# A change to a kernel

A Trainium2 kernel in Tile for eight cores. Each change is traced through the code before it is run; then its result is given, and at the end why.

## The inputs

From the reference program:

~~~python
D_MODEL = 1024
BATCH = 1
SEQ = 1024
DEPTH = 1
N_MIXERS = 2
N_HGRN = (DEPTH + N_MIXERS - 1) // N_MIXERS
N_CONV = DEPTH // N_MIXERS
HGRN_EXPAND = 128
HGRN_HEADS = D_MODEL // HGRN_EXPAND
HGRN_DK = HGRN_EXPAND
HGRN_FDIM = HGRN_HEADS * HGRN_DK
HGRN_DV = D_MODEL // HGRN_HEADS
HGRN_CHUNK = 64
CONV_WIDTH = 31
FFN_CONV_WIDTH = 3
D_FF = 2816
N_MOD = 6
EPS = 1e-6
kernel_name = "hybrid_hgrn2_conformer_convffn_adaln"
_drawn_inputs = setup_float32
def setup_float32(seed: int = 0) -> dict:
    key = jax.random.key(0)
    ks = jax.random.split(key, 24)
    D, F = D_MODEL, D_FF
    nrm = lambda k, shape, s: jax.random.normal(k, shape, jnp.float32) * s
    return {
        "x": nrm(ks[0], (BATCH, SEQ, D), 1.0),
        "c": nrm(ks[1], (BATCH, D), 1.0),
        "ada_w": nrm(ks[2], (DEPTH, D, N_MOD * D), 0.5 * D ** -0.5),
        "ada_b": nrm(ks[3], (DEPTH, N_MOD * D), 0.02),
        "pre_mix_g": 1.0 + nrm(ks[4], (DEPTH, D), 0.02),
        "post_mix_g": 1.0 + nrm(ks[5], (DEPTH, D), 0.02),
        "pre_ffn_g": 1.0 + nrm(ks[6], (DEPTH, D), 0.02),
        "post_ffn_g": 1.0 + nrm(ks[7], (DEPTH, D), 0.02),
        "hgrn_w_in": nrm(ks[8], (N_HGRN, D, 2 * HGRN_FDIM + 2 * D), D ** -0.5),
        "hgrn_lb_logits": nrm(ks[9], (DEPTH + 1, HGRN_FDIM), 1.0),
        "hgrn_gnorm_g": 1.0 + nrm(ks[10], (N_HGRN, HGRN_DV), 0.02),
        "hgrn_w_out": nrm(ks[11], (N_HGRN, D, D), D ** -0.5),
        "conv_w_in": nrm(ks[12], (N_CONV, D, 2 * D), D ** -0.5),
        "conv_b_in": nrm(ks[13], (N_CONV, 2 * D), 0.02),
        "conv_dw_w": nrm(ks[14], (N_CONV, CONV_WIDTH, D), CONV_WIDTH ** -0.5),
        "conv_dw_b": nrm(ks[15], (N_CONV, D), 0.02),
        "conv_ln_g": 1.0 + nrm(ks[16], (N_CONV, D), 0.02),
        "conv_ln_b": nrm(ks[17], (N_CONV, D), 0.02),
        "conv_w_out": nrm(ks[18], (N_CONV, D, D), D ** -0.5),
        "conv_b_out": nrm(ks[19], (N_CONV, D), 0.02),
        "ffn_w_up": nrm(ks[20], (DEPTH, D, 2 * F), D ** -0.5),
        "ffn_dw_w": nrm(ks[21], (DEPTH, FFN_CONV_WIDTH, 2 * F), FFN_CONV_WIDTH ** -0.5),
        "ffn_dw_b": nrm(ks[22], (DEPTH, 2 * F), 0.02),
        "ffn_w_down": nrm(ks[23], (DEPTH, F, D), F ** -0.5),
    }
def setup_float32(seed=0):
    import zlib
    import numpy as np
    out = dict(_drawn_inputs(seed))
    spreads = {}
    factors = {'pre_mix_g': 7.453,
     'post_mix_g': 8.0,
     'pre_ffn_g': 20.739,
     'post_ffn_g': 34.09,
     'hgrn_gnorm_g': 8.0,
     'ffn_dw_b': 21.505}
    for name, (base, spread) in spreads.items():
        noise = np.random.default_rng([zlib.crc32(name.encode()), seed]).standard_normal(out[name].shape)
        drawn = base * np.exp(spread * noise) if base else spread * noise
        out[name] = __import__('jax').numpy.asarray(drawn.astype(out[name].dtype))
    for name, factor in factors.items():
        out[name] = (out[name] * factor).astype(out[name].dtype)
    return out
def setup_inputs():
    return {k: jnp.asarray(v).astype(jnp.bfloat16) for k, v in setup_float32(0).items()}
~~~

## The kernel

This version passes the check below. Lines that stand in the diff are not repeated here, as marked.

~~~python
from concourse import mybir
import concourse.bass as bass
dt = mybir.dt
BF, F32 = dt.bfloat16, dt.float32
ACT = mybir.ActivationFunctionType
ALU = mybir.AluOpType
EPS = 1e-6
GROUP = [list(range(8))]
def input_shard_spec():
    return {}
def bc(ap, axis, n):
    ap = ap.unsqueeze(axis)
    shape = list(ap.shape)
    shape[axis] = n
    return ap.to_broadcast(shape)
def kernel(tc, ins, outs):
    nc = tc.nc
    v, s, g, t, sp = nc.vector, nc.scalar, nc.gpsimd, nc.tensor, nc.sync
    x = ins["x"][0]
    ada = ins["ada_w"][0]
    w_in = ins["hgrn_w_in"][0]
    wu_d = ins["ffn_w_up"][0]
    wd_d = ins["ffn_w_down"][0]
    out = outs[0][0]
    act = s.activation
    pid = sp.partition_id()
    pid_v = v.partition_id()
    P = tc.sbuf_pool(name="P", bufs=1)
    p = P.__enter__()
    PS = tc.psum_pool(name="PS", bufs=1)
    ps = PS.__enter__()
# ... lines 32 to 38 stand in the diff
                d.ins,
                dma_chain[-depth].ins.name,
                mybir.DependencyInfo(mybir.DependencyClass.Sync, mybir.DependencyReason.DATA),
# ... lines 42 to 79 stand in the diff
        sp.dma_start(
            out=w4[:, :, n, :],
            in_=w_in[:, bass.ds(pid * 128 + n * 1024, 128)].rearrange("(k p) c -> p k c", p=128),
# ... lines 83 to 190 stand in the diff
                junk = m.tile([128, 1024], BF, name="junk", bufs=2)
                if b == 0:
                    act(junk[:], xt[:, b, :], ACT.Square, accum_out=ssx[:, 2 * i + b : 2 * i + b + 1])
                else:
# ... lines 195 to 206 stand in the diff
                for b in range(4):
                    t.transpose(tp[:, kk, b * 128 : (b + 1) * 128], xns[b][:, (k0 + kk) * 128 : (k0 + kk + 1) * 128], ident[:])
            for kk in range(2):
# ... lines 210 to 300 stand in the diff
            bc(amask[:].bitcast(dt.uint16), 1, 4),
            at[:].rearrange("p m c j l -> p m (c j l)"),
        )
        kvs = []
        for half in range(2):
            kv = ps.tile([128, 4, 128], F32, name="kv", tag="kv", bufs=2)
            rows_ = slice(half * 64, half * 64 + 64)
            for b in range(4):
                t.matmul(kv[:, b, :], keT[rows_, b, :], vt[rows_, 4 * h + b, :], start=True, stop=True)
            kvs.append(kv)
        for q4 in range(2):
            gi = 2 * h + q4
            for c in range(4):
                cc_ = 4 * q4 + c
                kvc = kvs[cc_ % 2][:, cc_ // 2, :]
                cur = S32[gi][:, c, :]
                if gi == 0 and c == 0:
# ... lines 318 to 325 stand in the diff
                c = 8 * h + 2 * b + half
# ... lines 327 to 342 stand in the diff
            rso[:].rearrange("p (b l) -> p b l", l=128),
        )
        if h == 0:
# ... lines 346 to 361 stand in the diff
        for q in range(4):
            t.matmul(bp[:, q, :], bc(A3[:, hh * 4 + q], 1, 128), identf[:], start=True, stop=True)
        v.tensor_copy(Brow[:, hh * 512 : (hh + 1) * 512], bp[:].rearrange("p q c -> p (q c)"))
    xT = p.tile([128, 8, 130], BF, name="xT")
    xp = ps.tile([128, 8, 128], BF, name="xp", tag="tp", bufs=2)
    for k in range(8):
        t.transpose(xp[:, k, :], xo[:, k * 128 : (k + 1) * 128], ident[:])
    s.copy(xT[:, :, 2:130], xp[:])
    xhp = ps.tile([128, 8, 16], BF, name="xhp", tag="ms")
    for k in range(8):
        t.transpose(xhp[:, k, :], xh[:, k * 128 : (k + 1) * 128], ident[0:16, 0:16])
    xhs = p.tile([128, 8, 18], BF, name="xhs")
    v.memset(xhs[:, :, 0:2], 0.0)
    v.tensor_copy(xhs[:, :, 2:18], xhp[:])
    v.tensor_copy(xT[:, :, 0:2], xhs[:, :, bass.ds(pid_v * 2, 2)])
    hm = p.tile([128, 2], BF, name="hm")
    v.tensor_copy(hm[:], hmask[:, bass.ds(pid_v * 128, 2)])
    oR = p.tile([128, 8, 130], BF, name="oR")
    with tc.collective(replica_groups=GROUP, shared_outs=[oR[:]], sems=1, stream="a2a") as cc:
        (r_,) = cc.sems
        n = cc.remote_dma_broadcast_einops(oR[:], send[:], remote_sem=r_, rearrange="R p S f -> S p R f")
        cc.wait_inc(r_, n, acquire=[oR[:]])
    M.__exit__(None, None, None)
    PS.__exit__(None, None, None)
    L = tc.sbuf_pool(name="L", bufs=1, reuse_waits="tile")
    l = L.__enter__()
# ... lines 388 to 402 stand in the diff
            mm = 3 * q + i
# ... lines 404 to 482 stand in the diff
    L.__exit__(None, None, None)
    P.__exit__(None, None, None)
~~~

## The check

Each version is built for the chip and then run in the instruction-level simulator with its race detector on. The run must end, and the outputs must be finite and agree with the reference within bounds. A version can fail by a data race, a semaphore race, a deadlock, NaN or inf, wrong values, a read of memory that it has not written, or a refusal by the build. The simulator fills memory that was never written with NaN and refuses most reads of bytes that still belong to an earlier tile. Tile gives a tile its slot at its first write; tiles of one tag take their slots in the order in which the code first writes them, while other ready work may be reordered; a deadlock over slots is found when the kernel is built.

## Change 1, to the kernel above

~~~diff
--- before.py
+++ after.py
@@ -32,7 +32,7 @@
     M = tc.sbuf_pool(name="M", bufs=1)
     m = M.__enter__()
     dma_chain = []
-    def wload(dst, src, depth=3):
+    def wload(dst, src, depth=2):
         d = sp.dma_start(out=dst, in_=src)
         if len(dma_chain) >= depth:
             tc.add_manual_dep(
@@ -42,38 +42,34 @@
                 reason="throttle",
             )
         dma_chain.append(d)
-    crow = p.tile([8, 128], BF, name="crow")
-    sp.dma_start(out=crow[:], in_=ins["c"][0].rearrange("(k p) -> k p", p=128))
-    ada1 = m.tile([128, 8, 2, 128], BF, name="ada1")
-    for j in range(2):
-        sp.dma_start(
-            out=ada1[:, :, j, :],
-            in_=ada[:, bass.ds(pid * 128 + j * 1024, 128)].rearrange("(k p) c -> p k c", p=128),
+    def after(inst, prev):
+        tc.add_manual_dep(
+            inst.ins,
+            prev.ins.name,
+            mybir.DependencyInfo(mybir.DependencyClass.NoSync, mybir.DependencyReason.DATA),
+            reason="order",
         )
-    rowA = p.tile([128, 128], BF, name="rowA")
-    rowB = p.tile([128, 128], BF, name="rowB")
-    g.memset(rowA[:], 0.0)
-    g.memset(rowB[:], 0.0)
-    def rows(dst, lo, src):
+        return inst
+    NLE = "natural_log_exp_and_others"
+    tab0 = s.preload_act_table_set(NLE)
+    crow = p.tile([1, 128], BF, name="crow")
+    sp.dma_start(out=crow[:], in_=ins["c"][0][bass.ds(pid * 128, 128)].unsqueeze(0))
+    adaA = m.tile([128, 2048], BF, name="adaA")
+    sp.dma_start(out=adaA[:], in_=ada[bass.ds(pid * 128, 128), 0:2048])
+    adaB = m.tile([128, 4096], BF, name="adaB")
+    rowA = p.tile([112, 128], BF, name="rowA")
+    rowB = p.tile([88, 128], BF, name="rowB")
+    rowC = p.tile([59, 128], BF, name="rowC")
+    dww = ins["ffn_dw_w"][0]
+    def rows(dst, lo, src, eng):
         n = src.shape[0] // 128
-        s.dma_start(out=dst[lo : lo + n, :], in_=src.rearrange("(k p) -> k p", p=128))
-    a_rows = [(0, "pre_mix_g"), (8, "post_mix_g"), (16, "pre_ffn_g"), (24, "post_ffn_g"), (32, "ffn_dw_b")]
-    dww = ins["ffn_dw_w"][0]
-    sp.dma_start(
-        out=rowB[88:94, :],
-        in_=ins["ada_b"][0].rearrange("(j c) -> j c", c=1024)[:, bass.ds(pid * 128, 128)],
-    )
-    for lo, nm in a_rows:
-        rows(rowA, lo, ins[nm][0])
-    rows(rowA, 76, dww[2])
-    rows(rowA, 120, ins["hgrn_gnorm_g"][0])
-    sp.dma_start(out=rowA[121:123, :], in_=ins["hgrn_lb_logits"][:, bass.ds(pid * 128, 128)])
-    rows(rowB, 0, dww[0])
-    rows(rowB, 44, dww[1])
+        eng.dma_start(out=dst[lo : lo + n, :], in_=src.rearrange("(k p) -> k p", p=128))
+    rows(rowC, 0, ins["ada_b"][0], s)
+    rows(rowC, 48, ins["pre_mix_g"][0], s)
+    w4 = m.tile([128, 8, 4, 128], BF, name="w4")
     xb = []
-    w4 = m.tile([128, 8, 4, 128], BF, name="w4")
     def load_x(i):
-        xt = m.tile([128, 2, 1024], BF, name="xt", bufs=3)
+        xt = m.tile([128, 2, 1024], BF, name="xt", bufs=4)
         sp.dma_start(out=xt[:], in_=x[i * 256 : (i + 1) * 256, :].rearrange("(b p) d -> p b d", p=128))
         xb.append(xt)
     def load_w4(n):
@@ -83,108 +79,117 @@
         )
     load_x(0)
     load_x(1)
+    sp.dma_start(out=rowC[57:59, :], in_=ins["hgrn_lb_logits"][:, bass.ds(pid * 128, 128)])
     load_w4(1)
+    load_x(2)
+    load_x(3)
     load_w4(0)
     load_w4(2)
     load_w4(3)
-    load_x(2)
-    load_x(3)
-    ada2 = m.tile([128, 8, 4, 128], BF, name="ada2")
-    for j in range(4):
-        sp.dma_start(
-            out=ada2[:, :, j, :],
-            in_=ada[:, bass.ds(pid * 128 + (j + 2) * 1024, 128)].rearrange("(k p) c -> p k c", p=128),
-        )
+    sp.dma_start(out=adaB[:], in_=ada[bass.ds(pid * 128, 128), 2048:6144])
     xo = m.tile([128, 1024], BF, name="xo")
     sp.dma_start(out=xo[:], in_=x[bass.ds(pid * 128, 128), :])
+    hT = m.tile([128, 8, 1024], BF, name="hT")
+    ident = p.tile([128, 128], BF, name="ident")
+    v.memset(ident[:], 1.0)
+    g.affine_select(out=ident[:], in_=ident[:], pattern=[[-1, 128]], compare_op=ALU.is_equal, fill=0.0, base=0, channel_multiplier=1)
+    epst = p.tile([128, 1], F32, name="epst")
+    v.memset(epst[:], EPS)
+    rows(rowC, 56, ins["hgrn_gnorm_g"][0], g)
     xh = m.tile([16, 1024], BF, name="xh")
-    for b in range(8):
-        s.dma_start(out=xh[2 * b : 2 * b + 2, :], in_=x[b * 128 + 126 : b * 128 + 128, :])
+    g.dma_start(out=xh[:], in_=x.rearrange("(b t) d -> b t d", t=128)[:, 126:128, :])
+    rows(rowA, 0, ins["post_mix_g"][0], g)
+    rows(rowA, 8, ins["pre_ffn_g"][0], g)
+    rows(rowA, 16, ins["post_ffn_g"][0], g)
+    rows(rowA, 24, ins["ffn_dw_b"][0], g)
+    rows(rowA, 68, dww[2], g)
+    rows(rowB, 0, dww[0], g)
+    rows(rowB, 44, dww[1], g)
     wo = p.tile([128, 8, 1024], BF, name="wo", tag="wo")
     for k in range(0, 8, 2):
         wload(wo[:, k : k + 2, :], ins["hgrn_w_out"][0, k * 128 : (k + 2) * 128, :].rearrange("(k p) c -> p k c", p=128))
     wu0 = p.tile([128, 8, 2, 1408], BF, name="wu0")
-    for k in range(8):
-        for ab in range(2):
-            wload(wu0[:, k, ab, :], wu_d[k * 128 : (k + 1) * 128, ab * 2816 : ab * 2816 + 1408])
-    ident = p.tile([128, 128], BF, name="ident")
-    v.memset(ident[:], 1.0)
-    g.affine_select(out=ident[:], in_=ident[:], pattern=[[-1, 128]], compare_op=ALU.is_equal, fill=0.0, base=0, channel_multiplier=1)
-    identf = p.tile([128, 128], F32, name="identf")
-    v.tensor_copy(identf[:], ident[:])
-    ones = p.tile([128, 128], BF, name="ones")
-    v.memset(ones[:], 1.0)
-    amask = m.tile([128, 128], BF, name="amask")
-    v.memset(amask[:], 1.0)
-    g.affine_select(out=amask[:], in_=amask[:], pattern=[[1, 128]], compare_op=ALU.is_ge, fill=0.0, base=0, channel_multiplier=-1)
-    g.affine_select(out=amask[:, 64:128], in_=amask[:, 64:128], pattern=[[0, 64]], compare_op=ALU.is_ge, fill=0.0, base=-64, channel_multiplier=1)
-    smask = m.tile([128, 512], F32, name="smask")
-    g.memset(smask[:], 1.0)
-    g.memset(smask[:].rearrange("p (c l) -> p c l", l=64)[:, :, 0:1], 0.0)
-    hmask = p.tile([128, 1024], BF, name="hmask")
-    g.memset(hmask[:], 1.0)
-    g.memset(hmask[:, 0:2], 0.0)
-    epst = p.tile([128, 1], F32, name="epst")
-    v.memset(epst[:], EPS)
-    atm = [m.tile([128, 4, 128], BF, name=f"atm{h}") for h in range(2)]
-    kis = [[m.tile([128, 8, 64], BF, name=f"ki{h}_{i}") for i in range(1, 4)] for h in range(2)]
-    for h in range(2):
-        g.memset(atm[h][:], 0.0)
-        for i in range(2):
-            g.memset(kis[h][i][:], 0.0)
-    send = m.tile([128, 8, 130], BF, name="send")
-    g.memset(send[:, 0, 0:2], 0.0)
-    cps = ps.tile([128, 8], BF, name="cps", tag="ms")
-    t.transpose(cps[:], crow[:], ident[0:8, 0:8])
-    cT = p.tile([128, 8], F32, name="cT")
-    v.tensor_copy(cT[:], cps[:])
-    ce = p.tile([128, 8], F32, name="ce")
-    act(ce[:], cT[:], ACT.Exp, scale=-1.0)
+    CG = [(0, 256), (256, 512), (512, 768), (768, 1024), (1024, 1408)]
+    def load_wu(w, base):
+        for lo, hi in CG:
+            for ab in range(2):
+                c0_ = ab * 2816 + base
+                wload(w[:, :, ab, lo:hi], wu_d[:, c0_ + lo : c0_ + hi].rearrange("(k p) c -> p k c", p=128))
+    load_wu(wu0, 0)
+    one1 = p.tile([1, 1], BF, name="one1")
+    v.memset(one1[:], 1.0)
+    cps = ps.tile([128, 1], F32, name="cps", tag="ms")
+    t.matmul(cps[:], crow[:], one1[:], start=True, stop=True)
+    cT = p.tile([128, 2], F32, name="cT")
+    v.tensor_copy(cT[:, 0:1], cps[:])
+    v.tensor_scalar(cT[:, 1:2], cps[:], -80.0, None, ALU.max)
+    ce = p.tile([128, 1], F32, name="ce")
+    after(act(ce[:], cT[:, 1:2], ACT.Exp, scale=-1.0), tab0)
     v.tensor_scalar(ce[:], ce[:], 1.0, None, ALU.add)
     v.reciprocal(ce[:], ce[:])
-    cond = p.tile([128, 8], BF, name="cond")
-    v.tensor_mul(cond[:], cT[:], ce[:])
-    pA = p.tile([128, 128], F32, name="pA")
-    pB = p.tile([128, 128], F32, name="pB")
-    for src, dst in ((rowB, pB), (rowA, pA)):
-        tp = ps.tile([128, 128], BF, name="rps", tag="ms")
-        t.transpose(tp[:], src[:], ident[:])
-        v.tensor_copy(dst[:], tp[:])
+    cond = p.tile([128, 1], BF, name="cond")
+    v.tensor_mul(cond[:], cT[:, 0:1], ce[:])
+    pC = p.tile([128, 59], F32, name="pC")
     def matvec(adat, nj, off, name):
         mp = ps.tile([128, nj], F32, name=name + "ps", tag="ms")
         for j in range(nj):
-            for k in range(8):
-                t.matmul(mp[:, j : j + 1], adat[:, k, j, :], cond[:, k : k + 1], start=(k == 0), stop=(k == 7))
+            t.matmul(mp[:, j : j + 1], adat[:, j * 128 : (j + 1) * 128], cond[:], start=True, stop=True)
         mine = p.tile([128, nj], F32, name=name)
-        v.tensor_add(mine[:], mp[:], pB[:, 88 + off : 88 + off + nj])
+        v.tensor_copy(mine[:], mp[:])
         every = p.tile([128, 8, nj], F32, name=name + "e")
         with tc.collective(replica_groups=GROUP, shared_outs=[every[:]], sems=1, stream=name) as cc:
             (r,) = cc.sems
             n = cc.remote_dma_broadcast_einops(every[:], mine[:], remote_sem=r, repeat="R p f -> S p R f")
             cc.wait_inc(r, n, acquire=[every[:]])
-        return every
-    ev1 = matvec(ada1, 2, 0, "mod1")
+        mod = p.tile([128, nj], F32, name=name + "s")
+        v.tensor_reduce(mod[:], every[:].rearrange("p r j -> p j r"), mybir.AxisListType.X, ALU.add)
+        v.tensor_add(mod[:], mod[:], pC[:, off : off + nj])
+        return mod
+    tpc = ps.tile([128, 59], BF, name="tpc", tag="ms")
+    t.transpose(tpc[:], rowC[:], ident[0:59, 0:59])
+    v.tensor_copy(pC[:], tpc[:])
+    mod1 = matvec(adaA, 16, 0, "mod1")
     G1 = p.tile([128, 8], F32, name="G1")
-    sh1 = ev1[:, :, 0]
-    v.tensor_scalar(G1[:], ev1[:, :, 1], 1.0, None, ALU.add)
-    v.tensor_mul(G1[:], G1[:], pA[:, 0:8])
-    sh1c = p.tile([128, 8], F32, name="sh1c")
-    v.tensor_copy(sh1c[:], sh1)
+    v.scalar_tensor_tensor(G1[:], mod1[:, 8:16], 1.0, pC[:, 48:56], ALU.add, ALU.mult)
+    amask = m.tile([128, 128], BF, name="amask")
+    smask = m.tile([128, 512], F32, name="smask")
+    atm = [m.tile([128, 4, 128], BF, name=f"atm{h}") for h in range(2)]
+    kis = [[m.tile([128, 8, 64], BF, name=f"ki{h}_{i}") for i in range(1, 4)] for h in range(2)]
+    send = m.tile([128, 8, 130], BF, name="send")
+    g.memset(amask[:], 1.0)
+    g.affine_select(out=amask[:], in_=amask[:], pattern=[[1, 128]], compare_op=ALU.is_ge, fill=0.0, base=0, channel_multiplier=-1)
+    g.affine_select(out=amask[:, 64:128], in_=amask[:, 64:128], pattern=[[0, 64]], compare_op=ALU.is_ge, fill=0.0, base=-64, channel_multiplier=1)
+    g.memset(smask[:], 1.0)
+    g.memset(smask[:].rearrange("p (c l) -> p c l", l=64)[:, :, 0:1], 0.0)
+    for h in range(2):
+        g.memset(atm[h][:], 0.0)
+        for i in range(2):
+            g.memset(kis[h][i][:], 0.0)
+    g.memset(send[:, 0, 0:2], 0.0)
+    ones = p.tile([128, 128], BF, name="ones")
+    g.memset(ones[:], 1.0)
+    identf = p.tile([128, 128], F32, name="identf")
+    g.tensor_copy(identf[:], ident[:])
+    hmask = p.tile([128, 1024], BF, name="hmask")
+    g.memset(hmask[:], 1.0)
+    g.memset(hmask[:, 0:2], 0.0)
     lb = p.tile([128, 4], F32, name="lb")
-    v.tensor_sub(lb[:, 0:1], pA[:, 122:123], pA[:, 121:122])
+    v.tensor_sub(lb[:, 0:1], pC[:, 58:59], pC[:, 57:58])
+    v.tensor_scalar(lb[:, 0:1], lb[:, 0:1], 80.0, None, ALU.min)
     act(lb[:, 0:1], lb[:, 0:1], ACT.Exp)
     v.tensor_scalar(lb[:, 0:1], lb[:, 0:1], 1.0, None, ALU.add)
     v.reciprocal(lb[:, 0:1], lb[:, 0:1])
+    v.tensor_scalar(lb[:, 0:1], lb[:, 0:1], 4.54e-5, None, ALU.max)
     v.tensor_scalar(lb[:, 1:2], lb[:, 0:1], -0.5, 0.5, ALU.mult, ALU.add)
     v.tensor_scalar(lb[:, 2:3], lb[:, 0:1], 0.5, 0.5, ALU.mult, ALU.add)
     v.tensor_scalar(lb[:, 3:4], lb[:, 1:2], -1.0, None, ALU.mult)
     c1, c0, c1n = lb[:, 1:2], lb[:, 2:3], lb[:, 3:4]
-    gn = pA[:, 120:121]
-    hT = m.tile([128, 8, 1024], BF, name="hT")
+    gn = p.tile([128, 1], F32, name="gn")
+    v.tensor_scalar(gn[:], pC[:, 56:57], 0.25, None, ALU.mult)
     ssx = m.tile([128, 8], F32, name="ssx")
     rsx = m.tile([128, 8], F32, name="rsx")
+    lastexp = None
     for h in range(2):
-        xns = []
         for i in (2 * h, 2 * h + 1):
             xt = xb[i]
             for b in range(2):
@@ -195,12 +200,17 @@
                     v.scalar_tensor_tensor(
                         junk[:], xt[:, b, :], 1.0, xt[:, b, :], ALU.mult, ALU.mult, accum_out=ssx[:, 2 * i + b : 2 * i + b + 1]
                     )
-            c = slice(2 * i, 2 * i + 2)
-            act(rsx[:, c], ssx[:, c], ACT.Ln, bias=epst[:], scale=1.0 / 1024)
-            act(rsx[:, c], rsx[:, c], ACT.Exp, scale=-0.5)
+        c = slice(4 * h, 4 * h + 4)
+        lnx = act(rsx[:, c], ssx[:, c], ACT.Ln, bias=epst[:], scale=1.0 / 1024)
+        if h == 0:
+            after(lnx, tab0)
+        lastexp = act(rsx[:, c], rsx[:, c], ACT.Exp, scale=-0.5)
+    for h in range(2):
+        xns = []
+        for i in (2 * h, 2 * h + 1):
             for b in range(2):
-                v.tensor_scalar(xt[:, b, :], xt[:, b, :], rsx[:, 2 * i + b : 2 * i + b + 1], None, ALU.mult)
-                xns.append(xt[:, b, :])
+                v.tensor_scalar(xb[i][:, b, :], xb[i][:, b, :], rsx[:, 2 * i + b : 2 * i + b + 1], None, ALU.mult)
+                xns.append(xb[i][:, b, :])
         for k0 in range(0, 8, 2):
             tp = ps.tile([128, 2, 512], BF, name="tp", tag="tp", bufs=2)
             for kk in range(2):
@@ -210,91 +220,100 @@
                 k = k0 + kk
                 dst = hT[:, k, h * 512 : (h + 1) * 512]
                 if kk == 0:
-                    v.tensor_scalar(dst, tp[:, kk, :], G1[:, k : k + 1], sh1c[:, k : k + 1], ALU.mult, ALU.add)
+                    v.tensor_scalar(dst, tp[:, kk, :], G1[:, k : k + 1], mod1[:, k : k + 1], ALU.mult, ALU.add)
                 else:
-                    act(dst, tp[:, kk, :], ACT.Identity, scale=G1[:, k : k + 1], bias=sh1c[:, k : k + 1])
+                    act(dst, tp[:, kk, :], ACT.Identity, scale=G1[:, k : k + 1], bias=mod1[:, k : k + 1])
     vt = m.tile([128, 8, 128], BF, name="vt")
     S32 = [m.tile([128, 4, 128], F32, name=f"S32_{i}", bufs=1) for i in range(4)]
     S16 = [m.tile([128, 4, 128], BF, name=f"S16_{i}", bufs=1) for i in range(4)]
+    def proj(n, h):
+        pp = ps.tile([128, 512], F32, name="pj", tag="pj", bufs=2)
+        for k in range(8):
+            t.matmul(pp[:], w4[:, k, n, :], hT[:, k, h * 512 : (h + 1) * 512], start=(k == 0), stop=(k == 7))
+        return pp
+    def tl(name, dty=BF, shape=(128, 512)):
+        return m.tile(list(shape), dty, name=name, bufs=2)
+    th, lf, kk_, b_, e, qs, gs = [], [], [], [], [], [], []
     for h in range(2):
-        cols = slice(h * 512, (h + 1) * 512)
-        def proj(n):
-            pp = ps.tile([128, 512], F32, name="pj", tag="pj", bufs=2)
-            for k in range(8):
-                t.matmul(pp[:], w4[:, k, n, :], hT[:, k, cols], start=(k == 0), stop=(k == 7))
-            return pp
-        pf = proj(1)
-        th = m.tile([128, 512], F32, name="th", bufs=2)
-        act(th[:], pf[:], ACT.Tanh, scale=0.5)
-        pq = proj(0)
-        qs = m.tile([128, 512], BF, name="qs", bufs=2)
-        act(qs[:], pq[:], ACT.Silu)
-        pg = proj(3)
-        gs = m.tile([128, 512], BF, name="gs", bufs=2)
-        act(gs[:], pg[:], ACT.Silu)
+        pf = proj(1, h)
+        th.append(tl("th", F32))
+        a_ = act(th[h][:], pf[:], ACT.Tanh, scale=0.5)
+        if h == 0:
+            after(a_, lastexp)
+    tab1 = after(s.preload_act_table_set(NLE), a_)
+    for h in range(2):
+        lf.append(tl("lf", F32))
+        lnf = after(act(lf[h][:], th[h][:], ACT.Ln, scale=c1, bias=c0), tab1)
+    for h in range(2):
+        pq = proj(0, h)
+        thq = tl("thq", F32)
+        after(act(thq[:], pq[:], ACT.Tanh, scale=0.5), lnf)
+        qs.append(tl("qs"))
+        v.scalar_tensor_tensor(qs[h][:], thq[:], 1.0, pq[:], ALU.add, ALU.mult)
+    def vproj(h):
         pv = ps.tile([128, 4, 128], F32, name="pv", tag="pj", bufs=2)
         for b in range(4):
             for k in range(8):
                 t.matmul(pv[:, b, :], hT[:, k, h * 512 + b * 128 : h * 512 + (b + 1) * 128], w4[:, k, 2, :], start=(k == 0), stop=(k == 7))
-        v.tensor_copy(vt[:, 4 * h : 4 * h + 4, :], pv[:])
-        lf = m.tile([128, 512], F32, name="lf", bufs=2)
-        act(lf[:], th[:], ACT.Ln, scale=c1, bias=c0)
-        kk_ = m.tile([128, 512], BF, name="kk", bufs=2)
-        v.tensor_scalar(kk_[:], th[:], c1n, c1, ALU.mult, ALU.add)
-        b_ = m.tile([128, 512], F32, name="bcum", bufs=2)
-        v.tensor_tensor_scan(b_[:], smask[:], lf[:], 0.0, ALU.mult, ALU.add)
+        s.copy(vt[:, 4 * h : 4 * h + 4, :], pv[:])
+    lastg = []
+    def gproj(h):
+        pg = proj(3, h)
+        thg = tl("thq", F32)
+        lastg.append(after(act(thg[:], pg[:], ACT.Tanh, scale=0.5), lnf))
+        gs.append(tl("gs"))
+        v.scalar_tensor_tensor(gs[h][:], thg[:], 1.0, pg[:], ALU.add, ALU.mult)
+    qt, kt, kend, qi, E = [], [], [], [], []
+    offs = {1: 0, 2: 2, 3: 5}
+    def decay(h):
+        kk_.append(tl("kk"))
+        v.tensor_scalar(kk_[h][:], th[h][:], c1n, c1, ALU.mult, ALU.add)
+        b_ = tl("bcum", F32)
+        v.tensor_tensor_scan(b_[:], smask[:], lf[h][:], 0.0, ALU.mult, ALU.add)
         b4 = b_[:].rearrange("p (c j l) -> p c j l", j=4, l=16)
+        b16 = b_[:].rearrange("p (c l) -> p c l", l=16)
         r = b4[:, :, :, 7]
-        e = m.tile([128, 512], F32, name="e", bufs=2)
-        v.tensor_sub(
-            e[:].rearrange("p (c l) -> p c l", l=16),
-            b_[:].rearrange("p (c l) -> p c l", l=16),
-            bc(b_[:].rearrange("p (c l) -> p c l", l=16)[:, :, 7], 2, 16),
-        )
-        v.tensor_scalar(e[:], e[:], 80.0, -80.0, ALU.min, ALU.max)
-        qe = m.tile([128, 512], BF, name="qe", bufs=2)
-        ke_ = m.tile([128, 512], BF, name="ke", bufs=2)
+        e = tl("lf", F32)
+        v.tensor_sub(e[:].rearrange("p (c l) -> p c l", l=16), b16, bc(b16[:, :, 7], 2, 16))
+        X = tl("X", F32, (128, 8, 18))
+        for i in (1, 2, 3):
+            g.tensor_sub(X[:, :, offs[i] : offs[i] + i + 1], bc(r[:, :, i], 2, i + 1), r[:, :, 0 : i + 1])
+        g.tensor_copy(X[:, :, 9:13], r)
+        g.tensor_sub(X[:, :, 13:17], bc(b4[:, :, 3, 15], 2, 4), r)
+        g.tensor_copy(X[:, :, 17], b4[:, :, 3, 15])
+        qe, ke_ = tl("qe"), tl("ke")
+        act(ke_[:], e[:], ACT.Exp, scale=-1.0)
+        E.append(tl("E", F32, (128, 8, 18)))
+        act(E[h][:], X[:], ACT.Exp)
         act(qe[:], e[:], ACT.Exp)
-        act(ke_[:], e[:], ACT.Exp, scale=-1.0)
-        X = m.tile([128, 8, 18], F32, name="X", bufs=2)
-        off = 0
-        offs = {}
-        for i in (1, 2, 3):
-            v.tensor_sub(X[:, :, off : off + i + 1], bc(r[:, :, i], 2, i + 1), r[:, :, 0 : i + 1])
-            offs[i] = off
-            off += i + 1
-        v.tensor_copy(X[:, :, 9:13], r)
-        v.tensor_sub(X[:, :, 13:17], bc(b4[:, :, 3, 15], 2, 4), r)
-        v.tensor_copy(X[:, :, 17], b4[:, :, 3, 15])
-        E = m.tile([128, 8, 18], F32, name="E", bufs=2)
-        act(E[:], X[:], ACT.Exp)
-        qt = m.tile([128, 512], BF, name="qt", bufs=2)
-        kt = m.tile([128, 512], BF, name="kt", bufs=2)
-        v.tensor_mul(qt[:], qs[:], qe[:])
-        v.tensor_mul(kt[:], kk_[:], ke_[:])
-        kt4 = kt[:].rearrange("p (c j l) -> p c j l", j=4, l=16)
-        qt4 = qt[:].rearrange("p (c j l) -> p c j l", j=4, l=16)
-        kend = m.tile([128, 512], BF, name="kend", bufs=2)
-        qi = m.tile([128, 512], BF, name="qi", bufs=2)
-        for i in (1, 2, 3):
+        kt.append(tl("kt"))
+        v.tensor_mul(kt[h][:], kk_[h][:], ke_[:])
+        kt4 = kt[h][:].rearrange("p (c j l) -> p c j l", j=4, l=16)
+        kend.append(tl("kend"))
+        g.tensor_mul(kend[h][:].rearrange("p (c j l) -> p c j l", j=4, l=16), kt4, bc(E[h][:, :, 13:17], 3, 16))
+        qt.append(tl("qt"))
+        v.tensor_mul(qt[h][:], qs[h][:], qe[:])
+        qt4 = qt[h][:].rearrange("p (c j l) -> p c j l", j=4, l=16)
+        for i in (3, 2, 1):
             Ki = kis[h][i - 1]
-            v.tensor_mul(
+            (g if i == 1 else v).tensor_mul(
                 Ki[:].rearrange("p c (j l) -> p c j l", l=16)[:, :, 0 : i + 1, :],
                 kt4[:, :, 0 : i + 1, :],
-                bc(E[:, :, offs[i] : offs[i] + i + 1], 3, 16),
+                bc(E[h][:, :, offs[i] : offs[i] + i + 1], 3, 16),
             )
-        v.tensor_mul(kend[:].rearrange("p (c j l) -> p c j l", j=4, l=16), kt4, bc(E[:, :, 13:17], 3, 16))
-        v.tensor_mul(qi[:].rearrange("p (c j l) -> p c j l", j=4, l=16), qt4, bc(E[:, :, 9:13], 3, 16))
+        qi.append(tl("qi"))
+        g.tensor_mul(qi[h][:].rearrange("p (c j l) -> p c j l", j=4, l=16), qt4, bc(E[h][:, :, 9:13], 3, 16))
+    def scores(h):
         kp = ps.tile([128, 4, 128], BF, name="kp", tag="tp", bufs=2)
         for b in range(4):
-            t.transpose(kp[:, b, :], kend[:, b * 128 : (b + 1) * 128], ident[:])
-        keT = m.tile([128, 4, 128], BF, name="keT", bufs=2)
+            t.transpose(kp[:, b, :], kend[h][:, b * 128 : (b + 1) * 128], ident[:])
+        keT = tl("keT", BF, (128, 4, 128))
         s.copy(keT[:], kp[:])
         at = ps.tile([128, 4, 2, 4, 16], F32, name="at", tag="ao")
-        qt5 = qt[:].rearrange("p (m c j l) -> p m c j l", c=2, j=4, l=16)
+        qt5 = qt[h][:].rearrange("p (m c j l) -> p m c j l", c=2, j=4, l=16)
         for b in range(4):
             for i in range(4):
-                lhs = kt[:, b * 128 : (b + 1) * 128] if i == 0 else kis[h][i - 1][:, 2 * b : 2 * b + 2, :].rearrange("p c l -> p (c l)")
+                lhs = kt[h][:, b * 128 : (b + 1) * 128] if i == 0 else kis[h][i - 1][:, 2 * b : 2 * b + 2, :].rearrange("p c l -> p (c l)")
                 t.matmul(at[:, b, :, i, :], lhs, qt5[:, b, :, i, :], start=True, stop=True)
         v.copy_predicated(
             atm[h][:],
@@ -318,8 +337,9 @@
                     v.tensor_copy(cur, kvc)
                 else:
                     prev = S32[gi][:, c - 1, :] if c else S32[gi - 1][:, 3, :]
-                    v.scalar_tensor_tensor(cur, prev, E[:, cc_, 17:18], kvc, ALU.mult, ALU.add)
+                    v.scalar_tensor_tensor(cur, prev, E[h][:, cc_, 17:18], kvc, ALU.mult, ALU.add)
             s.copy(S16[gi][:], S32[gi][:])
+    def outputs(h):
         op = ps.tile([128, 512], F32, name="op", tag="ao")
         for b in range(4):
             for half in range(2):
@@ -327,16 +347,17 @@
                 o_ = op[:, b * 128 + half * 64 : b * 128 + half * 64 + 64]
                 t.matmul(o_, vt[:, 4 * h + b, :], atm[h][:, b, half * 64 : half * 64 + 64], start=True, stop=(c == 0))
                 if c:
-                    t.matmul(o_, S16[(c - 1) // 4][:, (c - 1) % 4, :], qi[:, (2 * b + half) * 64 : (2 * b + half) * 64 + 64], start=False, stop=True)
-        osq = m.tile([128, 512], BF, name="osq", bufs=2)
+                    t.matmul(o_, S16[(c - 1) // 4][:, (c - 1) % 4, :], qi[h][:, (2 * b + half) * 64 : (2 * b + half) * 64 + 64], start=False, stop=True)
+        osq = tl("osq")
         act(osq[:], op[:], ACT.Square)
-        og = m.tile([128, 512], F32, name="og", bufs=2)
-        v.scalar_tensor_tensor(og[:], op[:], gn, gs[:], ALU.mult, ALU.mult)
+        og = tl("thq", F32)
+        v.scalar_tensor_tensor(og[:], op[:], gn[:], gs[h][:], ALU.mult, ALU.mult)
         sso = ps.tile([128, 512], F32, name="sso", tag="pj", bufs=2)
         t.matmul(sso[:], ones[:], osq[:], start=True, stop=True)
-        rso = m.tile([128, 512], F32, name="rso", bufs=2)
-        act(rso[:], sso[:], ACT.Ln, bias=epst[:], scale=1.0 / 128)
-        act(rso[:], rso[:], ACT.Exp, scale=-0.5)
+        rso = tl("th", F32)
+        a = act(rso[:], sso[:], ACT.Ln, bias=epst[:], scale=1.0 / 512)
+        after(a, tab2)
+        a = act(rso[:], rso[:], ACT.Exp, scale=-0.5)
         v.tensor_mul(
             send[:, 4 * h : 4 * h + 4, 2:130],
             og[:].rearrange("p (b l) -> p b l", l=128),
@@ -346,16 +367,31 @@
             v.tensor_copy(send[:, 1:5, 0:2], send[:, 0:4, 128:130])
         else:
             v.tensor_copy(send[:, 5:8, 0:2], send[:, 4:7, 128:130])
-    ev2 = matvec(ada2, 4, 2, "mod2")
+    decay(0)
+    vproj(0)
+    scores(0)
+    decay(1)
+    vproj(1)
+    gproj(0)
+    gproj(1)
+    tab2 = after(s.preload_act_table_set(NLE), lastg[1])
+    outputs(0)
+    scores(1)
+    outputs(1)
+    mod2 = matvec(adaB, 32, 16, "mod2")
+    pA = p.tile([128, 112], F32, name="pA")
+    pB = p.tile([128, 88], F32, name="pB")
+    for src, dst, n in ((rowA, pA, 112), (rowB, pB, 88)):
+        tp = ps.tile([128, 112], BF, name="rps", tag="ms")
+        t.transpose(tp[:, 0:n], src[:], ident[0:n, 0:n])
+        v.tensor_copy(dst[:], tp[:, 0:n])
     A1 = p.tile([128, 8], F32, name="A1")
-    v.tensor_mul(A1[:], ev2[:, :, 0], pA[:, 8:16])
+    v.tensor_mul(A1[:], mod2[:, 0:8], pA[:, 0:8])
     A2 = p.tile([128, 8], F32, name="A2")
-    v.tensor_scalar(A2[:], ev2[:, :, 2], 1.0, None, ALU.add)
-    v.tensor_mul(A2[:], A2[:], pA[:, 16:24])
-    sh2 = p.tile([128, 8], F32, name="sh2")
-    v.tensor_copy(sh2[:], ev2[:, :, 1])
+    v.scalar_tensor_tensor(A2[:], mod2[:, 16:24], 1.0, pA[:, 8:16], ALU.add, ALU.mult)
+    sh2 = mod2[:, 8:16]
     A3 = p.tile([128, 8], F32, name="A3")
-    v.tensor_mul(A3[:], ev2[:, :, 3], pA[:, 24:32])
+    v.tensor_mul(A3[:], mod2[:, 24:32], pA[:, 16:24])
     Brow = p.tile([128, 1024], F32, name="Brow")
     for hh in range(2):
         bp = ps.tile([128, 4, 128], F32, name="bp", tag="ms")
@@ -388,15 +424,13 @@
     PS2 = tc.psum_pool(name="PS2", bufs=1, reuse_waits="tile")
     ps = PS2.__enter__()
     wu1 = l.tile([128, 8, 2, 1408], BF, name="wu1")
-    for k in range(8):
-        for ab in range(2):
-            wload(wu1[:, k, ab, :], wu_d[k * 128 : (k + 1) * 128, ab * 2816 + 1408 : ab * 2816 + 2816])
+    load_wu(wu1, 1408)
     wd = l.tile([128, 22, 1024], BF, name="wd")
     for k in range(0, 22, 2):
         wload(wd[:, k : k + 2, :], wd_d[k * 128 : (k + 2) * 128, :].rearrange("(k p) c -> p k c", p=128))
     nb = [3, 3, 2]
     ysq = l.tile([128, 8, 130], BF, name="ysq")
-    yt = []
+    u = l.tile([128, 8, 130], BF, name="u")
     for q in range(3):
         yp = ps.tile([128, 3, 130], F32, name="yp", tag="yp", bufs=3)
         for i in range(nb[q]):
@@ -404,79 +438,85 @@
             for hh in range(8):
                 t.matmul(yp[:, i, :], wo[:, hh, mm * 128 : (mm + 1) * 128], oR[:, hh, :], start=(hh == 0), stop=(hh == 7))
         act(ysq[:, 3 * q : 3 * q + nb[q], :], yp[:, 0 : nb[q], :], ACT.Square)
-        yt.append(yp)
+        for i in range(nb[q]):
+            mm = 3 * q + i
+            v.tensor_scalar(u[:, mm, :], yp[:, i, :], A1[:, mm : mm + 1], None, ALU.mult)
     def colnorm(sq, name):
         sp_ = ps.tile([128, 130], F32, name=name + "p", tag="nrm")
         for k in range(8):
             t.matmul(sp_[:], ones[:], sq[:, k, :], start=(k == 0), stop=(k == 7))
         rs = l.tile([128, 130], F32, name=name)
         act(rs[:], sp_[:], ACT.Ln, bias=epst[:], scale=1.0 / 1024)
-        act(rs[:], rs[:], ACT.Exp, scale=-0.5)
-        return rs
-    every = p.tile([128, 2, 8, 512], BF, name="every", tag="wo")
-    rs1 = colnorm(ysq, "rs1")
-    x1 = l.tile([128, 8, 130], F32, name="x1")
-    for mm in range(8):
-        v.scalar_tensor_tensor(x1[:, mm, :], yt[mm // 3][:, mm % 3, :], A1[:, mm : mm + 1], rs1[:], ALU.mult, ALU.mult)
-    v.tensor_add(x1[:], x1[:], xT[:])
+        rsb = l.tile([128, 130], BF, name=name + "b")
+        a = act(rsb[:], rs[:], ACT.Exp, scale=-0.5)
+        return rsb, a
+    every = p.tile([128, 4, 8, 256], BF, name="every", tag="wo")
+    rs1, _ = colnorm(ysq, "rs1")
+    x1 = l.tile([128, 8, 130], BF, name="x1")
     xsq = l.tile([128, 8, 130], BF, name="xsq")
-    act(xsq[:], x1[:], ACT.Square)
-    rs2 = colnorm(xsq, "rs2")
-    z = l.tile([128, 8, 130], F32, name="z")
-    v.tensor_mul(z[:], x1[:], bc(rs2[:], 1, 8))
+    for hh in range(2):
+        q = slice(4 * hh, 4 * hh + 4)
+        v.tensor_mul(u[:, q, :], u[:, q, :], bc(rs1[:], 1, 4))
+        v.tensor_add(x1[:, q, :], u[:, q, :], xT[:, q, :])
+        act(xsq[:, q, :], x1[:, q, :], ACT.Square)
+    rs2, lexp = colnorm(xsq, "rs2")
+    tab3 = after(s.preload_act_table_set("silu_and_others"), lexp)
+    z = l.tile([128, 8, 130], BF, name="z")
     h2 = l.tile([128, 8, 130], BF, name="h2")
-    for k in range(8):
-        if k % 3 == 2:
-            act(h2[:, k, :], z[:, k, :], ACT.Identity, scale=A2[:, k : k + 1], bias=sh2[:, k : k + 1])
-        else:
+    for hh in range(2):
+        q = slice(4 * hh, 4 * hh + 4)
+        v.tensor_mul(z[:, q, :], x1[:, q, :], bc(rs2[:], 1, 4))
+        for k in range(4 * hh, 4 * hh + 4):
             v.tensor_scalar(h2[:, k, :], z[:, k, :], A2[:, k : k + 1], sh2[:, k : k + 1], ALU.mult, ALU.add)
-    v.tensor_mul(h2[:, :, 0:2], h2[:, :, 0:2], bc(hm[:], 1, 8))
+        v.tensor_mul(h2[:, q, 0:2], h2[:, q, 0:2], bc(hm[:], 1, 4))
     gt = l.tile([128, 22, 128], BF, name="gt")
     for i in range(22):
         wu, ii = (wu0, i) if i < 11 else (wu1, i - 11)
-        up = ps.tile([128, 2, 130], F32, name="up", tag="up", bufs=2)
+        up = ps.tile([128, 2, 130], F32, name="up", tag="up", bufs=4)
         for ab in range(2):
             for k in range(8):
                 t.matmul(up[:, ab, :], wu[:, k, ab, ii * 128 : (ii + 1) * 128], h2[:, k, :], start=(k == 0), stop=(k == 7))
         cv = l.tile([128, 2, 128], F32, name="cv", bufs=4)
         for ab in range(2):
             ch = i + 22 * ab
-            act(cv[:, ab, :], up[:, ab, 2:130], ACT.Identity, scale=pA[:, 76 + ch : 77 + ch], bias=pA[:, 32 + ch : 33 + ch])
+            act(cv[:, ab, :], up[:, ab, 2:130], ACT.Identity, scale=pA[:, 68 + ch : 69 + ch], bias=pA[:, 24 + ch : 25 + ch])
             v.scalar_tensor_tensor(cv[:, ab, :], up[:, ab, 1:129], pB[:, 44 + ch : 45 + ch], cv[:, ab, :], ALU.mult, ALU.add)
             v.scalar_tensor_tensor(cv[:, ab, :], up[:, ab, 0:128], pB[:, ch : ch + 1], cv[:, ab, :], ALU.mult, ALU.add)
         sa = l.tile([128, 128], F32, name="sa", bufs=4)
-        act(sa[:], cv[:, 0, :], ACT.Silu)
+        lsilu = after(act(sa[:], cv[:, 0, :], ACT.Silu), tab3)
         g.tensor_mul(gt[:, i, :], sa[:], cv[:, 1, :])
-    x1t = l.tile([128, 8, 128], F32, name="x1t")
-    for hh in range(2):
-        xtp = ps.tile([128, 4, 128], F32, name="xtp", tag="yp", bufs=3)
-        for q in range(4):
-            t.transpose(xtp[:, q, :], x1[:, hh * 4 + q, 2:130], identf[:])
-        s.copy(x1t[:, hh * 4 : hh * 4 + 4, :], xtp[:])
-    y2 = [ps.tile([128, 512], F32, name=f"y2_{n}") for n in range(2)]
-    for f in range(22):
-        for n in range(2):
-            t.matmul(y2[n][:], gt[:, f, :], wd[:, f, n * 512 : (n + 1) * 512], start=(f == 0), stop=(f == 21))
+    tab4 = after(s.preload_act_table_set(NLE), lsilu)
+    x1t = l.tile([128, 8, 128], BF, name="x1t")
+    xtp = ps.tile([128, 8, 128], BF, name="xtp", tag="yp", bufs=3)
+    for q in range(8):
+        t.transpose(xtp[:, q, :], x1[:, q, 2:130], ident[:])
+    v.tensor_copy(x1t[:], xtp[:])
     ss3 = l.tile([128, 2], F32, name="ss3")
+    yb = l.tile([128, 2, 512], F32, name="yb")
     for n in range(2):
+        y2 = ps.tile([128, 512], F32, name="y2", tag="yp", bufs=3)
+        for f in range(22):
+            t.matmul(y2[:], gt[:, f, :], wd[:, f, n * 512 : (n + 1) * 512], start=(f == 0), stop=(f == 21))
         jk = l.tile([128, 512], BF, name="jk", bufs=2)
-        act(jk[:], y2[n][:], ACT.Square, accum_out=ss3[:, n : n + 1])
+        act(jk[:], y2[:], ACT.Square, accum_out=ss3[:, n : n + 1])
+        v.tensor_mul(yb[:, n, :], y2[:], Brow[:, n * 512 : (n + 1) * 512])
     v.tensor_add(ss3[:, 0:1], ss3[:, 0:1], ss3[:, 1:2])
-    act(ss3[:, 0:1], ss3[:, 0:1], ACT.Ln, bias=epst[:], scale=1.0 / 1024)
+    after(act(ss3[:, 0:1], ss3[:, 0:1], ACT.Ln, bias=epst[:], scale=1.0 / 1024), tab4)
     act(ss3[:, 0:1], ss3[:, 0:1], ACT.Exp, scale=-0.5)
-    fin = l.tile([128, 2, 512], BF, name="fin")
-    with tc.collective(replica_groups=GROUP, shared_outs=[every[:]], sems=2, stream="fin") as cc:
+    fin = l.tile([128, 4, 256], BF, name="fin")
+    x1f = x1t[:].rearrange("p k c -> p (k c)")
+    ybf = yb[:].rearrange("p k c -> p (k c)")
+    with tc.collective(replica_groups=GROUP, shared_outs=[every[:]], sems=4, stream="fin") as cc:
         incs = []
-        for n in range(2):
-            f1 = l.tile([128, 512], F32, name="f1", bufs=2)
-            v.scalar_tensor_tensor(f1[:], y2[n][:], ss3[:, 0:1], Brow[:, n * 512 : (n + 1) * 512], ALU.mult, ALU.mult)
-            v.tensor_add(fin[:, n, :], f1[:], x1t[:].rearrange("p k c -> p (k c)")[:, n * 512 : (n + 1) * 512])
+        for n in range(4):
+            c = slice(n * 256, (n + 1) * 256)
+            v.scalar_tensor_tensor(fin[:, n, :], ybf[:, c], ss3[:, 0:1], x1f[:, c], ALU.mult, ALU.add)
             incs.append(cc.remote_dma_broadcast_einops(every[:, n], fin[:, n, :], remote_sem=cc.sems[n], repeat="R p f -> S p R f"))
-        for n in range(2):
+        for n in range(4):
             cc.wait_inc(cc.sems[n], incs[n], acquire=[every[:, n]])
-    for n in range(2):
+    for n in range(4):
         sp.dma_start(
-            out=out[:, n * 512 : (n + 1) * 512].rearrange("(r p) f -> p r f", p=128),
+            out=out[:, n * 256 : (n + 1) * 256].rearrange("(r p) f -> p r f", p=128),
             in_=every[:, n],
         )
     PS2.__exit__(None, None, None)
~~~

### Trace

1. Hunks in diff order.
 - `wload` default depth 3→2. A new `after` adds NoSync edges, and `preload_act_table_set` calls appear.
 - `crow` becomes [1,128]. `adaA`/`adaB` hold this core's 128 rows of `ada_w`. `rowA`, `rowB` and the new `rowC` are re-packed. `xt` bufs go 3→4.
 - `xh` becomes one SWDGE DMA. `wu0` loads by column groups. `cps` comes from a matmul. `matvec` makes partial sums and reduces after the exchange. The memsets of `amask` and `ones` and the `tensor_copy` into `identf` move to GpSimd; lb and gn change.
 - The norm loop is split. Projections, `decay`, `vproj`, `gproj`, `scores` and `outputs` become functions sharing tags `th`, `lf`, `thq`, `pj`, `ao`.
 - mod2 indexing, `pA`/`pB`, the `wu1` load, `u`, bf16 `x1`/`z`, `up` bufs 4, `y2` under tag `yp`, and a final exchange in four parts with four semaphores.

2. Throttle: does `dma_chain[-depth]` stay in range? `len(dma_chain) >= 2` guards index -2. Each wload waits on the one two before it, always earlier in code, so no cycle arises. Groups 256·4+384 = 1408 cover `wu0[:, :, ab, 0:1408]`. The source `(k p) c -> p k c` gives row k·128+p, matching the read `wu[:, k, ab, ...]`.

3. Row tables. `rowC`: ada_b 6144/128 = 48 rows at 0..47, pre_mix 48..55, gnorm 56, logits 57..58; all 59 are written. `rowA`: 0, 8, 16, 24..67 (5632/128 = 44), 68..111. `rowB`: 0..43, 44..87. No row stays NaN. Readers: `pA[:, 68+ch]`, `pA[:, 24+ch]`, `pB[:, 44+ch]`, `pB[:, ch]`, with ch up to 43, end at 111, 67, 87 and 43. These close.

4. `t.transpose(tpc[:], rowC[:], ident[0:59, 0:59])` writes 59 bf16 elements, an odd count. Does that corrupt anything? The Trainium skill's PSUM page says a 2-byte transpose writes pairs as 4-byte words, and an odd count zeroes the half-word after the last element. The pairs start at column 0 with unit step, so columns 0..58 land right. Column 59 is zeroed, inside this tile's own padded bank. `v.tensor_copy(pC[:], tpc[:])` reads 0..58 only. Harmless to the values.

5. `g.dma_start(out=xh[:], in_=x.rearrange("(b t) d -> b t d", t=128)[:, 126:128, :])`: [16,1024] against [8,2,1024]. Are the elements in the same order? Row-major, source (b,t) is row 2b+t, exactly the removed `xh[2*b : 2*b+2]`; both hold 16384 elements. Whether the builder demands equal shapes is not printed; it stays a residual risk.

6. Modulation. `crow` (K=1) times `one1` puts c[pid·128+p] in partition p. silu uses `ce` from the clamped copy. `mp[:, j]` = sum over this core's 128 rows of ada column j·128+p. Each column is a complete group; a later `start=True` clears bits but not data, so earlier columns remain. The exchange gives every[p,r,j]; the reduce over r ("p j r") restores the full K=1024. The bias is added once, after the reduce, at pC off 0 or 16. Columns 0:8 are shift and 8:16 scale, as `G1` and the bias use them. For mod2, chunks are gate1, shift2, scale2, gate2 at 0, 8, 16, 24, matching A1, sh2, A2, A3. Values close. The operand order of `tensor_reduce` cannot be checked from the lines.

7. The `ms` bank, bufs=1: cps, tpc, mod1ps, mod2ps, rps twice, bp twice, xhp. Each is copied out by lines that precede the next first write. No cycle.

8. Norms: `ssx` slots 4h..4h+3 are written before `lnx` for that half. Four `xt` slots keep all of xb alive for the second loop.

9. Tags in M, two slots each. `th`: th0, th1, rso0, rso1. th0's last reader is `kk_` in decay(0), before outputs(0); th1's is in decay(1), also before it. `lf`: lf0, lf1, e0, e1; e0 needs the scan of decay(0), which precedes the `tensor_sub` into e. `thq`: two for q, two for g, two as og; thg0's reader is the gs0 product, which og0 itself needs. No slot waits on a later instruction.

10. PSUM PS: `pj` goes pf0, pf1, pq0, pq1, pv0, pv1, pg0, pg1, sso0, sso1. `ao` goes at0, op0, at1, op1. at0 is consumed by `copy_predicated` in scores(0); op0 by osq and og, before scores(1). Calls run decay(0), vproj(0), scores(0), decay(1), vproj(1), gproj, outputs(0), scores(1), outputs(1). `vt` is written before each kv matmul, and `S16[0..1]` before outputs(0). Can the NoSync edges loop? tab0→lnx→lastexp→th0, a_→tab1→lnf→thq and thg→tab2→rso all point backward in code on ScalarE. Closed.

11. Clamp removed from `e`: can exp overflow? lb ≥ 4.54e-5 bounds each ln step near -10. From position 7 to 15 are 8 steps, so |e| is about 80 and exp(80) ≈ 5.5e34, finite in bf16 and fp32. No inf.

12. Scales: qs = (tanh(q/2)+1)·q = 2·silu, so op = 2o; gs is doubled too. gn·0.25 cancels both factors. sso = 4Σo², with 1/512 giving the mean over 128 plus EPS. Exact match.

13. GpSimd operands, X, E, kt, kend, qi, kis and masks among them, are all SBUF; PSUM is untouched. Core k handles the same partitions throughout, and Tile tracks the cross-engine uses. kis[h][2] needs no memset, as i=3 writes all four blocks.

14. Space. In M, e, og and rso (4 KiB each) leave; thq (4 KiB) and one `xt` (4 KiB) arrive: down about 4 KiB. P gains about 1.5 KiB in `mod1e`/`mod2e` against smaller pA and pB. L loses x1, z, x1t and f1 bytes against u and yb. PS2: yp 3 + nrm 1 + up 4 = 8 banks, exactly full.

15. Tail. y2 tiles follow xtp under `yp`; each is one 2 KiB bank. Square and the `yb` product touch one bank from two engines; Tile serialises that. fin = yb·rs + x1f, with xtp[:, q, :] giving token rows and x1f column q·128+c. `every` [128,4,8,256] is 16 KiB as `wo` was, the sharing tag unchanged. Four sends use `cc.sems[n]`, each waited on by its own count with `acquire=[every[:, n]]`, before the output DMA of the same n. No increment serves two waits.

16. Precision: u, rs1, rs2, x1 and z become bf16, about 0.4% per rounding. Matmuls and norm sums stay in fp32. This adds modest relative error before the large gains, which scale signal and error together; wrong values look unlikely.

17. Weighing. No certain fault was found. The riskiest new access is reuse of `th` by rso, closed by the `kk_` reads in decay(0) and decay(1) before outputs(0). Residual risk is a builder refusal over the [8,2,1024]→[16,1024] DMA, the odd transpose or an argument order, and bf16 tolerance. The forecast is a pass.

Verdict before the run: it passes the check (chance of passing: 77 in 100).

### Result

The version passed the check.

## Why change 1 passed

A near version read memory that it had not written, or went out of bounds:

~~~text
concourse.bass_interp.WorkerFailure: Worker process crashed during simulation: 2 (exit code 1), 3 (exit code 1), 4 (exit code 1), 5 (exit code 1), 7 (exit code 1)
Worker 2 raised RuntimeError: Attempt to read data for sbuf tensor pC_180 (id: 28) accessed memory that's uninitialized
(The other workers' errors are in this exception's `raised`, and on stderr.)
~~~

From that version to this one:

~~~diff
--- before.py
+++ after.py
@@ -146,8 +146,8 @@
         v.tensor_add(mod[:], mod[:], pC[:, off : off + nj])
         return mod
-    mod1 = matvec(adaA, 16, 0, "mod1")
     tpc = ps.tile([128, 59], BF, name="tpc", tag="ms")
     t.transpose(tpc[:], rowC[:], ident[0:59, 0:59])
     v.tensor_copy(pC[:], tpc[:])
+    mod1 = matvec(adaA, 16, 0, "mod1")
     G1 = p.tile([128, 8], F32, name="G1")
     v.scalar_tensor_tensor(G1[:], mod1[:, 8:16], 1.0, pC[:, 48:56], ALU.add, ALU.mult)
~~~

The most delicate place is the bias read inside `matvec`. `mod` is finished with `v.tensor_add(mod[:], mod[:], pC[:, off : off + nj])`, and the call for `mod1` runs that line at once. `pC` gets its bytes only from `v.tensor_copy(pC[:], tpc[:])`. In this version `tpc`, the transpose of `rowC` and that copy all stand before `mod1 = matvec(adaA, 16, 0, "mod1")`, so the add is traced after the write and waits for it.

The near version called `matvec` first. Its add then read `pC[:, 0:16]` with no earlier write to depend on, and the later copy could only be ordered after the read. Its message says `Attempt to read data for sbuf tensor pC_180 (id: 28) accessed memory that's uninitialized`. The moved call is the only difference between the versions. The message names the tensor, not the reading instruction; that add is the only read of `pC` that the near version's code issues before the copy.

The rule comes from the Tile language: dependencies follow the access history as traced, so Tile does not move a read behind a write that the code issues later. The check refuses the unwritten read. The second call, `mod2 = matvec(adaB, 32, 16, "mod2")`, stands far below the copy in both versions.

On a chip. No chip run of this version is shown, and a pass in the simulator leaves that open.

The trace in hindsight. The forecast was right. On the place that the near version breaks the trace is incomplete: step 3 shows that all 59 rows of `rowC` are written, step 4 quotes the copy into `pC`, step 6 says the bias is added "at pC off 0 or 16", and step 7 lists tpc before mod1ps, but no step says that the copy must precede the `matvec` call. Step 17 ranks the reuse of `th` as riskiest instead. The pass settles, for this checker, the doubts left open in steps 5, 6 and 16: the `xh` DMA shapes, the operands of `tensor_reduce` and the bfloat16 tolerance. Those three rested on unseen builder rules or bounds.

To carry over. When a helper gains a read of an outer tile that it does not write itself, compare every call of the helper with the line that first writes that tile: in Tile the write must stand earlier in the code than the call.
